# A change to a kernel

A Trainium2 kernel in raw Bass. Each change is traced through the code before it is run; then its result is given, and at the end why.

## The inputs

From the reference program:

~~~python
D_MODEL = 1024
BATCH = 1
SEQ = 512
DEPTH = 2
DEC_BATCH = 8
DEC_SEQ = 8
PAST_LEN = 2048
PAGE_SIZE = 128
N_EVEN = (DEPTH + 1) // 2
N_ODD = DEPTH // 2
EPS = 1e-6
CHUNK = 128
A_W = D_MODEL // 2
A_G = 4
A_C = A_W // A_G
B_W = D_MODEL // 2
HB = 8
NB = B_W // HB
W_LORA = 64
A_LORA = 64
G_LORA = 128
P_B = 3 * B_W + W_LORA + A_LORA + G_LORA
GN_EPS = 64e-5
C_W = D_MODEL // 2
NBLK = 8
BW = C_W // NBLK
CONV_W = 4
LRU_C = 8.0
H_D = 8
HD = 64
N_KV = 2
H_I = 8
D_I = 32
TOPK_MAX = 256
Q_BLOCK = 128
P_D = H_D * HD + 2 * N_KV * HD + H_I * D_I + D_I + H_I
ROPE_THETA = 500000.0
P_EVEN = 2 * A_W + P_B
P_ODD = 2 * C_W + P_D
MEM = 256
XH = 4
XHD = D_MODEL // XH
D_FF = ((8 * D_MODEL // 3 + 255) // 256) * 256
kernel_name = 'hybrid_gmlp_rwkv7_rglru_dsa_decode_step'
~~~

The reference program's inputs, by name, type and shape:

~~~text
x_prompt: float32 [1, 512, 1024]
x_sample: float32 [8, 8, 1024]
mem_prompt: float32 [1, 256, 1024]
state_rwkv: float32 [1, 8, 8, 64, 64]
state_rwkv_shift: float32 [1, 8, 1792]
state_lru_h: float32 [1, 8, 512]
state_lru_conv: float32 [1, 8, 3, 512]
cache_attn_k: float32 [1, 160, 128, 2, 64]
cache_attn_v: float32 [1, 160, 128, 2, 64]
cache_attn_kidx: float32 [1, 160, 128, 32]
cache_mem_k: float32 [2, 8, 256, 4, 256]
cache_mem_v: float32 [2, 8, 256, 4, 256]
page_table: int32 [8, 16]
norm_mix: float32 [2, 1024]
norm_x: float32 [2, 1024]
norm_mem: float32 [2, 1024]
norm_ffn: float32 [2, 1024]
norm_final: float32 [1024]
w_xq: float32 [2, 1024, 1024]
w_xk: float32 [2, 1024, 1024]
w_xv: float32 [2, 1024, 1024]
w_xo: float32 [2, 1024, 1024]
w_ff_gate: float32 [2, 1024, 2816]
w_ff_up: float32 [2, 1024, 2816]
w_ff_down: float32 [2, 2816, 1024]
e_w_in: float32 [1, 1024, 2816]
e_w_out: float32 [1, 1024, 1024]
a_ln_g: float32 [1, 512]
a_ln_b: float32 [1, 512]
a_ws: float32 [1, 4, 128, 128]
a_bs: float32 [1, 4, 128]
b_mu: float32 [1, 1792]
b_w0: float32 [1, 512]
b_wB: float32 [1, 64, 512]
b_a0: float32 [1, 512]
b_aB: float32 [1, 64, 512]
b_gB: float32 [1, 128, 512]
b_kk: float32 [1, 512]
b_ka: float32 [1, 512]
b_rk: float32 [1, 8, 64]
b_gn_g: float32 [1, 512]
b_gn_b: float32 [1, 512]
o_w_in: float32 [1, 1024, 2088]
o_w_out: float32 [1, 1024, 1024]
c_conv_w: float32 [1, 4, 512]
c_conv_b: float32 [1, 512]
c_wx: float32 [1, 8, 64, 64]
c_bx: float32 [1, 512]
c_wa: float32 [1, 8, 64, 64]
c_ba: float32 [1, 512]
c_lambda: float32 [1, 512]
~~~

## The kernel

This version passes the check below. Parts that the changes do not touch are left out, as marked.

~~~python
from contextlib import ExitStack
import numpy as np
import concourse.bass as bass
from concourse import mybir
ALU = mybir.AluOpType
ACT = mybir.ActivationFunctionType
F32 = mybir.dt.float32
I32 = mybir.dt.int32
F32R = mybir.dt.float32r
AX_X = mybir.AxisListType.X
ds = bass.ds
P = 128
D = 1024
KT = D // P
TP, NS, LS = 512, 8, 8
TS = NS * LS
T = TP + TS
HT = T // 2
# ... lines 19 to 28 left out
NCH, CH = 4, 128
RC = 64
NRC = TP // RC
LEVELS = 6
SLOTS = 4
SLOT = 1408
DECAY = float(np.exp(-0.5))
TOPK_P, TOPK_S = 128, 256
LK = PAST + LS
BIG = 1e30
# ... lines 39 to 45 stand in the diff
_n = 0
for _name, _w in (("mix0", 8), ("mix1", 8), ("x0", 8), ("x1", 8), ("mem0", 8), ("mem1", 8), ("ffn0", 8), ("ffn1", 8),
                  ("final", 8), ("ln_g", 4), ("ln_b", 4), ("mu", 14), ("w0", 4), ("a0", 4), ("k_k", 4), ("k_a", 4),
                  ("r_k", 4), ("gn_g", 4), ("gn_b", 4), ("conv_w", 16), ("conv_b", 4), ("bx", 4), ("ba", 4),
                  ("lam", 4)):
    PCOL[_name] = (_n, _w)
    _n += _w
NPAR = _n
def shape_constants():
    c = {}
# ... lines 56 to 90 left out
    c["spread"] = f(e)
# ... lines 92 to 100 left out
    c["seq_cols"] = f(np.broadcast_to((np.arange(64)[None, :] // LS == np.arange(NS)[:, None]).reshape(1, -1),
                                      (P, NS * 64)))
    c["seq_rows"] = f((i[:, None] % 64) // LS == np.arange(NS)[None, :])
    return c
def rotary(head, theta=500000.0):
# ... lines 106 to 108 left out
    pos = np.concatenate([np.arange(TP), np.tile(PAST + np.arange(LS), NS)]).astype(np.float32)
# ... lines 110 to 123 left out
class Chain:
# ... lines 125 to 131 left out
    def enter(self, i, per):
        self.base, self.per, self.k = self.n, per, 0
        self.n = i * per + self.base
    def leave(self, count):
        assert self.k == self.per, (self.k, self.per)
        self.n = self.base + count * self.per
# ... lines 138 to 140 left out
    def __init__(self, src, n_out, kt, per_out=1):
        self.src, self.n_out, self.kt, self.per_out = src, n_out, kt, per_out
# ... lines 143 to 157 left out
def build(nc, a, out):
# ... lines 159 to 161 left out
    def S(name):
        if name not in sems:
            sems[name] = ctx.enter_context(nc.semaphore(name))
        return sems[name]
    with ctx:
# ... lines 167 to 169 left out
        H = sb("H", KT * T)[:, :].rearrange("p (k t) -> p k t", k=KT)
        PJt = sb("PJ", EW_T * T)
        PJ = PJt[:, :].rearrange("p (k t) -> p k t", k=EW_T)
# ... lines 173 to 186 left out
        ps = ctx.enter_context(nc.psum_tensor("ps", [P, 8, 512], F32))
        def C(name):
            o, w = CCOL[name]
            return cst[:, o:o + w]
# ... lines 191 to 193 left out
        def two(ap):
            return ap.rearrange("p (a b) -> p a b", a=2)
        def pair(b):
            return ps[:, b:b + 2, 0:HT]
# ... lines 198 to 215 left out
        def weights_in(sp, g):
            src = a[g.src]
            w = g.kt * P
            for at, k, reps in g.steps():
                def body(it):
                    for j in range(k):
# ... lines 222 to 224 left out
                        sp.dma_start(ring[:, b % SLOTS, 0:w], src[it * SLOTS + (at + j)]).then_inc(S(f"slot{b % SLOTS}"), 16)
# ... lines 226 to 255 left out
        def take(dve, g, dst, add):
            for at, k, reps in g.steps():
                def body(it):
                    for j in range(k):
# ... lines 260 to 266 left out
                        if add:
                            nc.vector.tensor_tensor(d, pair(bank), d, ALU.add).then_inc(S("out_taken"), 1)
                        else:
                            nc.vector.tensor_copy(d, pair(bank)).then_inc(S("out_taken"), 1)
# ... lines 271 to 305 left out
        def high(act, g, it, c):
# ... lines 307 to 310 left out
            nc.scalar.activation(WH[:, c % 2, :], ring[:, b % SLOTS, 0:D], ACT.Copy).then_inc(S("w_high"), 1)
# ... lines 312 to 315 left out
        def split_high(act, g, ready=None, step=None):
            for c in range(2):
                high(act, g, 0, c)
            for k in range(KT):
                if ready:
                    ready(k)
                nc.scalar.activation(HH[:, k, :], H[:, k, :], ACT.Copy).then_inc(S("h_high"), 1)
# ... lines 323 to 337 left out
        def split_take(dve, g, dst=None, add=False, step=None):
            def take_one(it, c):
# ... lines 340 to 342 left out
                if add:
                    nc.vector.tensor_tensor(d, pair(bank), d, ALU.add).then_inc(S("out_taken"), 1)
                else:
                    nc.vector.tensor_copy(d, pair(bank)).then_inc(S("out_taken"), 1)
# ... lines 347 to 356 left out
        def norm_act(act, n, x_ready):
# ... lines 358 to 361 left out
            nc.scalar.activation(two(RMS), pair(4), ACT.Sqrt, bias=eps[:, 0:1], scale=1.0 / D).then_inc(S("norm_root"), 1)
# ... lines 363 to 369 left out
        def norm_dve(dve, n, x_ready, gain, link, g=None):
# ... lines 371 to 396 left out
        def bc(ap, n):
            return ap.unsqueeze(1).broadcast_to([ap.shape[0], n, ap.shape[1]])
        def a_act(act):
# ... lines 400 to 403 left out
            nc.scalar.activation(two(A_MU), pair(6), ACT.Sqrt, bias=eps[:, 0:1], scale=1.0 / AW).then_inc(S("a_root"), 1)
        def column_sums(pe, src, bank, lhsT, n=4):
# ... lines 406 to 431 left out
        def a_dve(dve, link):
# ... lines 433 to 453 left out
            nc.vector.tensor_tensor(H[:, 0:4, 0:TP], A_U[:, :, 0:TP], ps[:, 0:4, :], ALU.mult).then_inc(S("a_out"), 1)
# ... lines 455 to 459 left out
        KI, LC = PJ[:, 0:4, :], PJ[:, 4:8, :]
# ... lines 461 to 474 left out
        TM = carve(2048).rearrange("p (x q n) -> p x q n", x=4, q=4)
        ALt = carve(2560)
        AL = ALt.rearrange("p (l q n) -> p l q n", l=5, q=4)
        MTb, Mb, Yb, Gb, W1, Ub, Sb, AKK = (f4(carve(512)) for _ in range(8))
        ARt = carve(512).rearrange("p (q x n) -> p q x n", q=4, x=2)
        RDc = f4(carve(256))
        PC = carve(4)
        S0 = carve(NS * 256).rearrange("p (b q n) -> p b q n", b=NS, q=4)
        assert at[0] <= 13584, at
        W1b, Ub2, Vb2, Sbb = (f4(ALt[:, n * 512:(n + 1) * 512]) for n in range(4))
        def seqs(ap):
            return ap.rearrange("p k (b t) -> p k b t", b=NS)
        def b_pre_dve(dve, link):
# ... lines 488 to 502 left out
            nc.vector.tensor_copy(SHO[:, :, 0:1], PB[:, :, TP - 1:TP]).then_inc(S("b_shift"), 1)
            nc.vector.tensor_copy(SHO[:, :, 1:9], seqs(PB[:, :, TP:T])[:, :, :, LS - 1]).then_inc(S("b_shift"), 1)
# ... lines 505 to 509 left out
            for k in range(4):
                nc.vector.tensor_tensor_scan(LC[:, k, :], RESET, KD[:, k, :], 0.0, ALU.mult, ALU.add).then_inc(S("b_scan"), 1)
            dve.wait_ge(S("b_sig"), 10)
            dve.wait_ge(S("b_products"), 3)
            nc.vector.tensor_copy(GT, all_banks).then_inc(S("b_gate"), 1)
# ... lines 515 to 526 left out
            nc.vector.tensor_tensor(KD, LC, KD, ALU.subtract).then_inc(S("b_before"), 1)
# ... lines 528 to 534 left out
        all_banks = ps[:, :, 0:HT]
        def b_pre_act(act):
# ... lines 537 to 542 left out
            for k in range(4):
                nc.scalar.activation(two(KD[:, k, :]), pair(2 * k), ACT.Sigmoid, bias=G("w0", k)).then_inc(S("b_sig"), 1)
            act.wait_ge(S("b_products"), 2)
            for k in range(4):
                nc.scalar.activation(two(BI[:, k, :]), pair(2 * k), ACT.Sigmoid, bias=G("a0", k)).then_inc(S("b_sig"), 1)
# ... lines 548 to 552 left out
            nc.scalar.activation(RD, LC, ACT.Exp, scale=-1.0).then_inc(S("b_decay"), 1)
            act.wait_ge(S("b_decay"), 2)
            nc.scalar.activation(LC, LC, ACT.Exp).then_inc(S("b_decay"), 1)
# ... lines 556 to 580 left out
        def banks(b):
            return f4(ps[:, b, :])
        def spread(dst, src, mask=None):
            d = dst.rearrange("p q (h t) -> p q h t", h=2)
            s = src.unsqueeze(2).broadcast_to([P, 4, 2, 64])
            m = heads3.unsqueeze(1).broadcast_to([P, 4, 2, 64]) if mask is None else mask
            return nc.vector.tensor_tensor(d, s, m, ALU.mult)
# ... lines 588 to 600 left out
        def chunk_pe(pe, n, levels, sample):
# ... lines 602 to 618 left out
            for l in range(1, levels):
# ... lines 620 to 627 left out
                for s, qs in enumerate(STREAMS):
# ... lines 629 to 631 left out
                    for j, q in enumerate(range(4)[qs]):
# ... lines 633 to 635 left out
            mm4(6, TM[:, 0], MTb)
            mm4(7, AKK, TM[:, 3]).then_inc(S("c_w1mm"), 1)
# ... lines 638 to 641 left out
            for q in range(4):
                nc.tensor.matmul(banks(4)[:, q, :], W1[:, q, :], Sb[:, q, :], start=True, stop=False)
                mm = nc.tensor.matmul(banks(4)[:, q, :], MTb[:, q, :], Gb[:, q, :], start=False, stop=True)
# ... lines 645 to 647 left out
            for q in range(4):
                o = ps[:, 5, q * 64:(q + 1) * 64]
                nc.tensor.matmul(o, Sb[:, q, :], RDc[:, q, :], start=True, stop=False)
                nc.tensor.matmul(o, Ub[:, q, :], ARt[:, q, 0, :], start=False, stop=False)
                mm = nc.tensor.matmul(o, TM[:, 3, q, :], ARt[:, q, 1, :], start=False, stop=True)
            for q in range(4):
                nc.tensor.matmul(banks(7)[:, q, :], TM[:, 1, q, :], Ub[:, q, :], start=True, stop=False)
                mm = nc.tensor.matmul(banks(7)[:, q, :], TM[:, 2, q, :], TM[:, 3, q, :], start=False, stop=True)
            mm.then_inc(S("c_smm"), 1)
        def chunk_act(act, n, levels, sample):
            act.wait_ge(S("c_turned"), n + 1)
            nc.scalar.activation(TM.rearrange("p x q n -> p x (q n)"), ps[:, 0:4, :], ACT.Copy).then_inc(S("c_tm"), 1)
            for l in range(1, levels):
                for s, qs in enumerate(STREAMS):
                    act.wait_ge(S("c_ymm"), 2 * (5 * n + l) + (s - 1))
                    nc.scalar.activation(Yb[:, qs], stream(3 * s, s), ACT.Copy).then_inc(S("c_y"), 1)
            act.wait_ge(S("c_w1mm"), n + 1)
            nc.scalar.activation(W1, banks(6), ACT.Copy).then_inc(S("c_w1"), 1)
# ... lines 666 to 668 left out
            nc.scalar.activation(KD[:, :, ds(n * 64, 64)], ps[:, 5, 0:256].rearrange("p (q t) -> p q t", q=4),
                                 ACT.Copy).then_inc(S("c_yout"), 1)
        def chunk_pool(pool, n, levels, sample):
            pool.wait_ge(S("c_at"), n + 1)
            for l in range(1, levels):
                nc.gpsimd.tensor_tensor(AL[:, l - 1], AT4, bc(C(f"level{l}"), 4), ALU.mult).then_inc(S("c_level"), 1)
        AT4 = Ub
        def spread_x(x, n, k):
            spread(XB[:, x], (KD, BI, KI, V)[x][:, :, ds(n * 64 + 64 * k, 64)]).then_inc(S("c_spread"), 1)
        def chunk_rest(n, k):
            nc.vector.tensor_copy(RDc, RD[:, :, ds(n * 64 + 64 * k, 64)]).then_inc(S("c_spread"), 1)
            nc.vector.tensor_copy(PC, LC[:, :, ds(n * 64 + (64 * k + 63), 1)].rearrange("p q o -> p (q o)"))\
              .then_inc(S("c_spread"), 1)
        def chunk_dve(dve, n, levels, sample, link):
            strict, incl = (C("strict_s"), C("incl_s")) if sample else (C("strict"), C("incl"))
            dve.wait_ge(S("c_products"), n + 1)
            nc.vector.tensor_tensor(AT4, banks(4), bc(strict, 4), ALU.mult).then_inc(S("c_at"), 1)
            dve.wait_ge(S("c_at"), n + 1)
            link(nc.vector.tensor_tensor(MTb, AT4, bc(C("level0"), 4), ALU.mult))
            nc.vector.tensor_tensor(MTb, bc(C("ident"), 4), MTb, ALU.subtract).then_inc(S("c_mt0"), 1)
            nc.vector.tensor_tensor(AKK, banks(5), bc(strict, 4), ALU.mult).then_inc(S("c_masked"), 1)
            for x in range(2):
                nc.vector.tensor_tensor(ARt[:, :, x, :], banks(6)[:, :, 64 * x:64 * x + 64], bc(incl, 4), ALU.mult)\
                  .then_inc(S("c_masked"), 1)
            dve.wait_ge(S("c_mturned"), n + 1)
            nc.vector.tensor_copy(Mb, banks(7)).then_inc(S("c_m0"), 1)
            for l in range(1, levels):
                if not sample and 2 <= l < 6:
                    spread_x(l - 2, n, 1)
                for s, qs in enumerate(STREAMS):
# ... lines 699 to 702 left out
            nc.vector.tensor_copy(Gb, banks(7)).then_inc(S("c_g"), 1)
            if sample:
                return
            dve.wait_ge(S("c_umm"), n + 1)
            nc.vector.tensor_scalar(Ub, banks(4), -1.0, None, ALU.mult).then_inc(S("c_u"), 1)
            dve.wait_ge(S("c_smm"), n + 1)
            link(nc.vector.tensor_tensor(Sb, Sb, banks(7), ALU.add))
            link(nc.vector.tensor_tensor(Sb, Sb, PC.unsqueeze(2).broadcast_to([P, 4, P]), ALU.mult))
            chunk_rest(n, 1)
        def sample_state_pe(pe):
            pe.wait_ge(S("c_g"), NRC + 1)
            pe.wait_ge(S("c_w1"), NRC + 1)
# ... lines 715 to 766 stand in the diff
            flat = lambda v: v.rearrange("p k (a b) -> p (k a) b", a=2)
            link(nc.vector.scalar_tensor_tensor(flat(KD), all_banks, -1.0 / 64, flat(KD), ALU.mult, ALU.add))
            nc.vector.tensor_tensor(RD, KD, KD, ALU.mult).then_inc(S("b_ysq"), 1)
            dve.wait_ge(S("b_root"), 2)
            link(nc.vector.reciprocal(LC, LC))
            link(nc.vector.tensor_tensor(KD, KD, LC, ALU.mult))
            for k in range(4):
                link(nc.vector.tensor_scalar(KD[:, k, :], KD[:, k, :], G("gn_g", k), G("gn_b", k), ALU.mult, ALU.add))
            for k in range(4):
                nc.vector.scalar_tensor_tensor(LC[:, k, :], R[:, k, :], G("r_k", k), K[:, k, :], ALU.mult, ALU.mult)\
                  .then_inc(S("b_bonus"), 1)
            dve.wait_ge(S("b_products"), 7)
            link(nc.vector.tensor_tensor(flat(RD), all_banks, flat(V), ALU.mult))
            link(nc.vector.tensor_tensor(RD, RD, KD, ALU.add))
            nc.vector.tensor_tensor(RD, RD, GT, ALU.mult).then_inc(S("b_out"), 1)
        def b_post_pe(pe):
            pe.wait_ge(S("c_yout"), NRC + CREDIT)
            pe.wait_ge(S("s_state"), NS)
# ... lines 785 to 789 left out
            head_sums(LC).then_inc(S("b_products"), 1)
        def b_post_act(act):
            act.wait_ge(S("b_products"), 6)
            nc.scalar.activation(LC.rearrange("p k (a b) -> p (k a) b", a=2), all_banks, ACT.Sqrt, bias=eps[:, 1:2],
# ... lines 794 to 830 left out
        def memory_product(pe, g, keys):
            for at, k, reps in g.steps():
# ... lines 833 to 849 left out
                with pe.Fori(0, reps) as it:
# ... lines 851 to 864 left out
        def cross_pool(pool, l):
# ... lines 866 to 870 left out
            with pool.Fori(0, XH) as h:
                n = h + 4 * l
                pool.wait_ge(S("x_logits"), n + CREDIT)
                nc.gpsimd.tensor_copy(XQS, XQ[:, ds(h * 2, 2), 0:TP]).then_inc(S("x_q"), 1)
                for i in range(2):
                    pool.wait_ge(S("y_logits"), h * 2 + max(8 * l + i - 1, 0) + CREDIT)
                    for hh in range(XH):
                        q = XQ[:, 2 * hh:2 * hh + 2, ds(h * (2 * LS) + (TP + i * LS), LS)]
                        nc.gpsimd.tensor_copy(YQZ[i][:, 2 * hh:2 * hh + 2, LS * hh:LS * hh + LS], q).then_inc(S("y_q"), 1)
                pool.wait_ge(S("x_outmm"), n + CREDIT)
                nc.gpsimd.tensor_copy(XVS, MV[:, :, ds(h * XHD, XHD)]).then_inc(S("x_v"), 1)
        def cross_pe(pe, l):
            def x_logits(h, k):
                n = h + (4 * l + k)
                pe.wait_ge(S("x_q"), n + 1)
                pe.wait_ge(S("x_p"), n * 4 + CREDIT)
# ... lines 887 to 892 left out
            def y_logits(h, i):
# ... lines 894 to 896 left out
                pe.wait_ge(S("y_p"), m + CREDIT)
# ... lines 898 to 901 left out
                mm.then_inc(S("y_logits"), 1)
            def turn(h, last):
# ... lines 904 to 920 left out
                mm.then_inc(S("x_outmm"), 1)
# ... lines 922 to 943 left out
        def cross_dve(dve, l, link):
# ... lines 945 to 949 left out
            def y_maxima(h, i):
                m = h * 2 + (8 * l + i)
                dve.wait_ge(S("y_logits"), m + 1 + CREDIT)
# ... lines 953 to 955 left out
            def turn(h, last):
                n = h + 4 * l
                dve.wait_ge(S("x_p"), n * 4 + 4 + CREDIT)
# ... lines 959 to 967 left out
                for i in range(2):
                    m = h * 2 + (8 * l + i)
                    dve.wait_ge(S("y_p"), m + 1 + CREDIT)
# ... lines 971 to 976 left out
                for i in range(2):
# ... lines 978 to 980 left out
                    nc.vector.tensor_copy(H[:, :, ds(h * (2 * LS) + (TP + i * LS), LS)], o).then_inc(S("y_out"), 1)
# ... lines 982 to 987 left out
        def cross_act(act, l):
            def x_exp(h, k):
# ... lines 990 to 992 left out
                for i in range(4):
                    nc.scalar.activation(XP[:, i, :], ps[:, i // 2, (i % 2) * MEM:(i % 2 + 1) * MEM], ACT.Exp,
                                         bias=XST[:, 4 + i:5 + i], scale=XSC, accum_out=XST[:, 8 + i:9 + i])\
                      .then_inc(S("x_p"), 1)
            def y_exp(h, i):
                m = h * 2 + (8 * l + i)
                act.wait_ge(S("y_bias"), m + 1)
                nc.scalar.activation(YP[i], ps[0:32, 6, 0:MEM], ACT.Exp, bias=YST[:, 4 * i + 1:4 * i + 2], scale=XSC,
                                     accum_out=YST[:, 4 * i + 2:4 * i + 3]).then_inc(S("y_p"), 1)
            def turn(h, last):
# ... lines 1003 to 1006 left out
                act.wait_ge(S("x_outmm"), h + (4 * l + 1) + CREDIT)
# ... lines 1008 to 1016 left out
        def gate_step(act, g, l):
            def step(it, c):
                if c % 2 == 0:
                    nc.scalar.activation(two(SGt[:, c // 2 % 2, :]), pair(2 * ((g.o0 + c) % 2)), ACT.Silu).then_inc(S("silu"), 1)
# ... lines 1021 to 1037 left out
        Q1, K1, V1, QI, KW = PJ[:, 8:12, :], PJ[:, 12, :], PJ[:, 13, :], PJ[:, 14:16, :], PJ[:, 16, :]
# ... lines 1039 to 1047 left out
        def c_dve(dve, link):
            taken(G_OIN)(dve)
            dve.wait_ge(S("lru_in"), 16 * 3)
            nc.vector.tensor_copy(CO[:, :, 0:3], XI[:, :, TP - 3:TP]).then_inc(S("l_conv_out"), 1)
            for b in range(NS):
                nc.vector.tensor_copy(CO[:, :, 3 + 3 * b:6 + 3 * b], XI[:, :, TP + LS * b + LS - 3:TP + LS * b + LS])\
                  .then_inc(S("l_conv_out"), 1)
            for k in range(4):
                w = lambda j: G("conv_w", 4 * j + k)
                link(nc.vector.tensor_scalar(XC[:, k, :], XI[:, k, :], w(3), G("conv_b", k), ALU.mult, ALU.add))
                xs = XC[:, k, TP:T].rearrange("p (b t) -> p b t", b=NS)
                xi = XI[:, k, TP:T].rearrange("p (b t) -> p b t", b=NS)
                for j in (2, 1, 0):
                    d = 3 - j
                    for o, i in ((XC[:, k, d:TP], XI[:, k, 0:TP - d]), (xs[:, :, d:LS], xi[:, :, 0:LS - d]),
                                 (xs[:, :, 0:d], LCV[:, k, :, j:3])):
                        nc.vector.scalar_tensor_tensor(o, i, w(j), o, ALU.mult, ALU.add).then_inc(S("l_tap"), 1)
# ... lines 1065 to 1070 left out
            link(nc.vector.tensor_scalar(LR, LU, 2.0, None, ALU.add))
# ... lines 1072 to 1074 left out
            link(nc.vector.tensor_scalar(LP, LR, 1.0 / 17, 1.0 / 15, ALU.mult, ALU.add))
            for c in (13, 11, 9, 7, 5, 3, 1):
                link(nc.vector.tensor_tensor(LP, LP, LR, ALU.mult))
                link(nc.vector.tensor_scalar(LP, LP, 1.0 / c, None, ALU.add))
# ... lines 1079 to 1084 left out
            link(nc.vector.tensor_scalar(TM1, GA, -1.0, 1.0, ALU.mult, ALU.add))
# ... lines 1086 to 1091 left out
            first = seqs(GX[:, :, TP:T])[:, :, :, 0]
            afirst = seqs(CA[:, :, TP:T])[:, :, :, 0]
            link(nc.vector.tensor_tensor(LH0, LH0, afirst, ALU.mult))
            link(nc.vector.tensor_tensor(first, first, LH0, ALU.add))
            link(nc.vector.memset(afirst, 0.0))
            for k in range(4):
                link(nc.vector.tensor_tensor_scan(XC[:, k, :], CA[:, k, :], GX[:, k, :], 0.0, ALU.mult, ALU.add))
            nc.vector.tensor_copy(HO[:, :, 0:1], XC[:, :, TP - 1:TP]).then_inc(S("l_h_out"), 1)
            nc.vector.tensor_copy(HO[:, :, 1:9], seqs(XC[:, :, TP:T])[:, :, :, LS - 1]).then_inc(S("l_h_out"), 1)
            dve.wait_ge(S("l_decay"), 10)
            nc.vector.tensor_tensor(H[:, 0:4, :], XC, GP, ALU.mult).then_inc(S("l_out"), 1)
        def c_act(act):
            taken(G_OIN)(act)
            act.wait_ge(S("l_logs"), 1)
            nc.scalar.activation(LU, LU, ACT.Exp, scale=-1.0).then_inc(S("l_exp"), 1)
            for x, (dst, bias) in enumerate(((GX, "bx"), (GA, "ba"))):
                act.wait_ge(S("l_gates"), x + 1)
                for k in range(4):
                    nc.scalar.activation(two(dst[:, k, :]), pair(2 * k), ACT.Sigmoid, bias=G(bias, k)).then_inc(S("l_sig"), 1)
            act.wait_ge(S("l_logs"), 2)
            act.wait_ge(S("l_sig"), 8)
            for k in range(4):
                nc.scalar.activation(CA[:, k, :], GA[:, k, :], ACT.Exp, scale=LS8[:, k:k + 1]).then_inc(S("l_decay"), 1)
# ... lines 1115 to 1120 stand in the diff
        def c_pe(pe):
            pe.wait_ge(S("l_tap"), 36)
            for x in range(2):
                if x:
                    pe.wait_ge(S("l_sig"), 4)
                for k in range(4):
                    for h in range(2):
                        mm = nc.tensor.matmul(ps[:, 2 * k + h, 0:HT], WXA[:, x, k, :], XC[:, k, h * HT:(h + 1) * HT],
                                              start=True, stop=True)
                mm.then_inc(S("l_gates"), 1)
        ROT = H[:, 4:8, :]
        RT = PJ[:, 17:21, :]
# ... lines 1133 to 1155 left out
        QG = carve(512)
        DST = carve(16)
        assert at[0] <= 13600, at
        KS = [PJt[:, 2048 * i:2048 * (i + 1)] for i in range(2)]
        VS = [PMt[:, 2048 * i:2048 * (i + 1)].rearrange("p (g d) -> p g d", g=NPG) for i in range(2)]
        flat = lambda v: v.rearrange("p k (a b) -> p (k a) b", a=2)
        def d_rope_pe(pe):
            pe.wait_ge(S("l_sig"), 8)
            for k in range(4):
# ... lines 1165 to 1171 stand in the diff
                    mm = nc.tensor.matmul(ps[:, o + h, 0:HT], lhsT, src[:, h * HT:(h + 1) * HT], start=True, stop=True)
            mm.then_inc(S("d_rot"), 1)
            pe.wait_ge(S("d_roped"), 2)
            for h in range(2):
                mm = nc.tensor.matmul(ps[:, h, 0:HT], C("rotrep")[0:32, :], KW[0:32, h * HT:(h + 1) * HT], start=True, stop=True)
            mm.then_inc(S("d_rot"), 1)
            for j in range(4):
                nc.tensor.transpose(ps[:, 2, j * P:(j + 1) * P], V1[:, j * P:(j + 1) * P], C("ident"))
                nc.tensor.transpose(ps[:, 3, j * P:(j + 1) * P], KW[:, j * P:(j + 1) * P], C("ident"))
            for b in range(NS):
                nc.tensor.transpose(ps[0:LS, 4 + b // 4, (b % 4) * P:(b % 4 + 1) * P], V1[:, TP + b * LS:TP + (b + 1) * LS], C("ident"))
            nc.tensor.matmul(ps[0:TS, 6, 0:TS], C("spread")[32:40, :], KW[32:40, TP:T], start=True, stop=True)
            for h in range(8):
# ... lines 1185 to 1198 stand in the diff
            link(nc.vector.tensor_tensor(K1, K1, RT[:, 0, :], ALU.add))
            for k in range(2):
                link(nc.vector.tensor_tensor(two(RT[:, 1 + k, :]), pair(2 + 2 * k), two(ROT[:, 3, :]), ALU.mult))
            link(nc.vector.tensor_tensor(QI, QI, bc(ROT[:, 2, :], 2), ALU.mult))
            link(nc.vector.tensor_tensor(QI, QI, RT[:, 1:3, :], ALU.add))
            nc.vector.tensor_tensor(two(KR), pair(6), two(ROT[:, 2, :]), ALU.mult).then_inc(S("d_roped"), 1)
            dve.wait_ge(S("d_roped"), 2)
            dve.wait_ge(S("d_rot"), 3)
            link(nc.vector.tensor_tensor(two(RT[:, 0, :]), pair(0), two(ROT[:, 3, :]), ALU.mult))
            link(nc.vector.tensor_tensor(KR, KR, RT[:, 0, :], ALU.add))
            dve.wait_ge(S("d_rot"), 4)
# ... lines 1210 to 1215 left out
            nc.vector.scalar_tensor_tensor(WSA, ps[0:TS, 6, 0:TS], iw, C("same_t")[0:TS], ALU.mult, ALU.mult).then_inc(t, 1)
            nc.vector.tensor_copy(QIS, ps[0:32, 7, :].rearrange("p (h b t) -> p b h t", h=8, b=NS)).then_inc(t, 1)
            dve.wait_ge(t, 5)
            nc.vector.tensor_tensor(WSB, bc(WSA, NS), seq_cols[0:TS], ALU.mult).then_inc(t, 1)
            dve.wait_ge(t, 6)
        blocks = [(i, h) for i in range(1, 4) for h in range(8)]
        def d_score_pe(pe):
            pe.wait_ge(S("d_ready"), 6)
            for n, (i, h) in enumerate(blocks):
                if n >= 2:
                    pe.wait_ge(S("i_relu"), n - 1)
                r = slice(32 * (h % 4), 32 * (h % 4) + 32)
                nc.tensor.matmul(ps[:, n % 2, 0:(i + 1) * P], QI[r, h // 4, i * P:(i + 1) * P], KR[r, 0:(i + 1) * P],
                                 start=True, stop=True).then_inc(S("i_dot"), 1)
        def d_score_act(act):
            for n, (i, h) in enumerate(blocks):
# ... lines 1232 to 1235 left out
        def d_score_dve(dve, link):
            link(nc.vector.tensor_copy(MB[:, 0, 0:P], C("causal")))
            for n, (i, h) in enumerate(blocks):
# ... lines 1239 to 1241 left out
                if h:
                    dve.wait_ge(S("i_sum"), n)
                    ins = nc.vector.scalar_tensor_tensor(m, RL[n % 2][:, 0:w], WI[:, i, h:h + 1], m, ALU.mult, ALU.add)
# ... lines 1245 to 1247 left out
                if h == 7:
                    dve.wait_ge(S("i_sum"), n + 1)
                    link(nc.vector.tensor_tensor(MB[:, i, i * P:w], MB[:, i, i * P:w], C("causal"), ALU.add))
            with dve.Fori(0, TOPK_P // 8) as r:
# ... lines 1252 to 1259 left out
            for i in range(1, 4):
                m = MB[:, i, 0:(i + 1) * P]
                link(nc.vector.tensor_scalar(m, m, TAKEN, BIG, ALU.is_equal, ALU.mult))
                nc.vector.tensor_scalar(m, m, -BIG, None, ALU.add).then_inc(S("mask"), 1)
            dve.wait_ge(S("mask"), 3)
        def d_prompt_pool(pool):
            pool.wait_ge(S("d_ready"), 6)
            with pool.Fori(0, 4) as g:
                pool.wait_ge(S("p_logits"), g * 4 + CREDIT)
                nc.gpsimd.tensor_copy(QG, Q1[:, ds(g, 1), 0:TP].rearrange("p o t -> p (o t)")).then_inc(S("p_q"), 1)
        def d_prompt_pe(pe):
            def logits(g, i):
# ... lines 1272 to 1275 left out
                for v in range(2):
                    r = slice(64 * v, 64 * v + 64)
# ... lines 1278 to 1304 left out
        def d_prompt_dve(dve, link):
# ... lines 1306 to 1312 left out
            with dve.Fori(0, 4) as g:
                link.enter(g, 4 * 2)
                for i in range(4):
# ... lines 1316 to 1330 left out
                    dst = H[:, ds(g + 4, 1), i * P:w].rearrange("p o t -> p (o t)")
                    nc.vector.tensor_copy(dst, ps[:, 4, 0:P]).then_inc(S("p_out"), 1)
            link.leave(4)
            link(nc.vector.tensor_scalar(SS, SS, TAKEN, BIG, ALU.is_equal, ALU.mult))
            nc.vector.tensor_scalar(SS, SS, -BIG, None, ALU.add).then_inc(S("mask"), 1)
        def d_prompt_act(act):
            with act.Fori(0, 4) as g:
                for i in range(4):
# ... lines 1339 to 1345 left out
                    nc.scalar.activation(PTP[:, :, 0:w], ps[:, 2:4, 0:w], ACT.Copy).then_inc(S("p_pt"), 1)
        def pages_in(sp):
# ... lines 1348 to 1351 left out
            def ki(b, i, again):
                if again:
                    sp.wait_ge(S("t_chunk"), b * 5 + (5 * i - 5))
                for g in range(NPG):
                    sp.dma_start(KS[i][0:32, g * PAGE:(g + 1) * PAGE],
                                 a["pool_ki"][ds(page(b, i, g), 1)].rearrange("o d n -> (o d) n")).then_inc(S(f"pages{i}"), 16)
            def kv(b, i, again):
# ... lines 1359 to 1366 left out
                for g, pg in enumerate(numbers):
                    sp.dma_start(VS[i][:, g, :], a["pool_v"][ds(pg, 1)].rearrange("o n d -> (o n) d")).then_inc(S(f"pv{i}"), 16)
# ... lines 1369 to 1381 left out
        def d_index_pool(pool):
            nc.gpsimd.memset(WSs, 0.0).then_inc(S("zeroed"), 1)
            pool.wait_ge(S("zeroed"), 3)
            with pool.Fori(0, NS) as b:
# ... lines 1386 to 1388 left out
                nc.gpsimd.tensor_copy(KNb, KR[0:32, ds(b * LS + TP, LS)]).then_inc(S("t_copy"), 1)
                nc.gpsimd.tensor_copy(WSs[:, 0:TS], WSB[:, ds(b, 1), :].rearrange("p o t -> p (o t)")).then_inc(S("t_copy"), 1)
        def d_index_pe(pe):
            pe.wait_ge(S("i_relu"), len(blocks))
            def add(b, i, c, first):
# ... lines 1394 to 1396 left out
                nc.tensor.matmul(ps[:, 2 + c, 0:w], WSs, RL[k % 2][0:TS, 0:w], start=first, stop=True,
                                 skip_group_check=True).then_inc(S("t_sum"), 1)
# ... lines 1399 to 1435 left out
        def d_index_dve(dve, link):
            dve.wait_ge(S("t_sum"), 5 * NS + CREDIT)
            nc.vector.tensor_copy(SS[:, 0:PAST].rearrange("p (c n) -> p c n", c=4), ps[0:TS, 2:6, :]).then_inc(S("d_ready"), 1)
            nc.vector.tensor_tensor(SS[:, PAST:LK], ps[0:TS, 6, 0:LS], C("causal_n")[0:TS], ALU.add).then_inc(S("d_ready"), 1)
            dve.wait_ge(S("d_ready"), 8)
        def d_sample_pool(pool):
            nc.gpsimd.memset(QB, 0.0).then_inc(S("zeroed"), 1)
            pool.wait_ge(S("zeroed"), 4)
            with pool.Fori(0, NS) as b:
                pool.wait_ge(S("u_logits"), b + CREDIT)
                for v in range(2):
                    r = slice(64 * v, 64 * v + 64)
                    nc.gpsimd.tensor_copy(QB[r, 32 * v:32 * v + 32].rearrange("p (g t) -> p g t", g=4),
                                          Q1[r, :, ds(b * LS + TP, LS)]).then_inc(S("u_copy"), 1)
                nc.gpsimd.tensor_copy(MRb, C("mask_rows")[0:TS, ds(b * 64, 64)]).then_inc(S("u_copy"), 1)
                pool.wait_ge(S("u_outmm"), b + CREDIT)
                nc.gpsimd.tensor_copy(VNb, VN[:, ds(b, 1), :].rearrange("p o d -> p (o d)")).then_inc(S("u_copy"), 1)
# ... lines 1453 to 1488 left out
        def d_sample_dve(dve, link):
            st = lambda j, n=1: DST[0:TS, j:j + n]
            def maxima(b, k):
                dve.wait_ge(S("u_logits"), b + (k + 1) + CREDIT)
                nc.vector.tensor_reduce(st(0), ps[0:TS, 0:4, :], mybir.AxisListType.XY, ALU.max).then_inc(S("u_max"), 1)
                nc.vector.tensor_reduce(st(1), ps[0:TS, 4, 0:LS], AX_X, ALU.max).then_inc(S("u_max"), 1)
                dve.wait_ge(S("u_max"), b * 2 + (2 * k + 2))
                link(nc.vector.tensor_tensor(st(2), st(0), st(1), ALU.max))
                nc.vector.tensor_scalar(st(3), st(2), -0.125, None, ALU.mult).then_inc(S("u_bias"), 1)
            def rest(b, last):
# ... lines 1499 to 1501 left out
                nc.vector.tensor_scalar(ZS, ZS, st(7), None, ALU.mult).then_inc(S("u_normed"), 1)
# ... lines 1503 to 1534 left out
        def _(sp):
# ... lines 1536 to 1539 left out
            def cache_in(l):
# ... lines 1541 to 1545 left out
                for h in range(1, XH):
                    for i in range(2):
                        sp.wait_ge(S("y_logits"), h * 2 + (8 * l + i - 1) + CREDIT)
# ... lines 1549 to 1563 left out
        def _(pool):
            nc.gpsimd.memset(ones[:, :], 1.0).then_inc(S("consts_set"), 1)
            for name in CREDITED:
                pool.sem_inc(S(name), CREDIT)
            for j, v in enumerate((EPS, GN_EPS, 1e-12)):
# ... lines 1569 to 1572 left out
            for dst, name in ((WS, "ws"), (WSS, "wss"), (BS, "bs"), (BSS, "bss")):
                pool.dma_start(dst, a[name]).then_inc(S("a_in"), 16)
            for dst, name in ((LORA, "lora"), (SH0, "sh0"), (RESET, "reset"), (S0, "s0")):
                pool.dma_start(dst, a[name]).then_inc(S("b_in"), 16)
# ... lines 1577 to 1579 left out
            pool.dma_start(out["cv"], A_V[:, :, TP:T]).then_inc(S("cv_stored"), 16)
            with pool.Fori(0, NRC) as n:
# ... lines 1582 to 1585 left out
            pool.wait_ge(S("s_state"), NS)
            pool.dma_start(out["rs"], S0).then_inc(S("b_stored"), 16)
            for hh in range(2):
                r = slice(64 * hh, 64 * hh + 64)
                pool.dma_start(out["rp"][hh], Sb[r, :, r]).then_inc(S("b_stored"), 16)
            pool.wait_ge(S("b_stored"), 64)
            for l in range(2):
# ... lines 1593 to 1595 left out
                cross_pool(pool, l)
                pool.dma_start(out["mk"][l], MK).then_inc(S("m_stored"), 16)
                pool.dma_start(out["mv"][l], MV).then_inc(S("m_stored"), 16)
                pool.wait_ge(S("m_stored"), 32 * (l + 1))
                if l == 1:
                    break
                taken(G_OIN)(pool)
                for dst, name in ((WXA, "wxa"), (LH0, "lh0"), (LCV, "lcv")):
                    pool.dma_start(dst, a[name]).then_inc(S("lru_in"), 16)
                pool.dma_start(ROT, a["rot"]).then_inc(S("rotary_in"), 16)
# ... lines 1606 to 1611 stand in the diff
                pool.dma_start(out["k"], K1).then_inc(S("d_stored"), 16)
                pool.dma_start(out["ki"], KR[0:32]).then_inc(S("d_stored"), 16)
                d_index_pool(pool)
                d_prompt_pool(pool)
                d_sample_pool(pool)
                pool.wait_ge(S("c_stored"), 32)
                pool.wait_ge(S("d_stored"), 48)
                pool.wait_ge(S("u_out"), 2 * NS + CREDIT)
            normed(pool, 6)
            pool.dma_start(out["y"], H).then_inc(S("y_stored"), 16)
# ... lines 1622 to 1624 left out
        def _(pe):
# ... lines 1626 to 1633 left out
            with pe.Fori(0, NRC) as n:
# ... lines 1635 to 1664 left out
        def _(act):
# ... lines 1666 to 1671 left out
            with act.Fori(0, NRC) as n:
# ... lines 1673 to 1756 left out
def kernel(**i):
# ... lines 1758 to 1839 left out
    rows = lambda v: v.swapaxes(0, 1).reshape(-1, *v.shape[2:])
# ... lines 1841 to 1843 left out
    state = lambda s: s.reshape(2, 64, -1, 4, 64).transpose(2, 3, 0, 4, 1).reshape(1, -1, 8, 64, 64)
# ... lines 1845 to 1855 left out
~~~

## The check

Each version is built for the chip and then run in the instruction-level simulator with its race detector on. The run must end, and the outputs must be finite and agree with the reference within bounds. A version can fail by a data race, a semaphore race, a deadlock, NaN or inf, wrong values, a read of memory that it has not written, or a refusal by the build. The simulator fills memory that was never written with NaN and refuses most reads of bytes that still belong to an earlier tile.

## Change 1, to the kernel above

~~~diff
--- before.py
+++ after.py
@@ -39,7 +39,7 @@
 TAKEN = -3e38
 EW_T, OW_T = 22, 17
 CREDIT = 1
-CREDITED = ("c_yout", "s_read", "s_smm", "x_outmm", "y_logits", "x_p", "y_p",
+CREDITED = ("c_yout", "x_outmm", "y_logits", "x_p", "y_p",
             "y_out", "x_out", "x_turned", "silu", "p_logits", "p_masked", "p_pt", "p_out",
             "p_turned", "p_outmm", "t_sum", "u_outmm", "u_exp", "u_out", "u_turned", "u_logits", "x_logits")
 PCOL = {}
@@ -715,52 +715,71 @@
             for q in range(4):
                 nc.tensor.matmul(ps[:, q, 0:P], MTb[:, q, :], Gb[:, q, :], start=True, stop=True)
                 nc.tensor.matmul(ps[:, 4 + q, 0:64], TM[:, 3, q, :], ARt[:, q, 1, :], start=True, stop=True)
-            with pe.Fori(0, NS) as b:
-                pe.wait_ge(S("s_operands"), b * 2 + 2)
-                for q in range(4):
-                    nc.tensor.matmul(ps[:, q, 0:P], W1b[:, q, :], Sbb[:, q, :], start=False, stop=True,
-                                     skip_group_check=True)
-                    mm = nc.tensor.matmul(ps[:, 4 + q, ds(b * LS, LS)], Sbb[:, q, :], RDc[:, q, ds(b * LS, LS)],
-                                          start=False, stop=True, skip_group_check=True)
-                mm.then_inc(S("s_read"), 1)
+            with pe.Fori(0, NS // 2) as b2:
+                for i, (w, st) in enumerate(READ):
+                    b = b2 * 2
+                    pe.wait_ge(S("s_operands"), b * 2 + (2 * i + 2))
+                    for q in range(4):
+                        nc.tensor.matmul(ps[:, q, 0:P], w[:, q, :], st[:, q, :], start=False, stop=True,
+                                         skip_group_check=True)
+                        mm = nc.tensor.matmul(ps[:, 4 + q, ds(b * LS + i * LS, LS)], st[:, q, :], RDc[:, q, ds(b * LS + i * LS, LS)],
+                                              start=False, stop=True, skip_group_check=True)
+                    mm.then_inc(S("s_read"), 1)
             pe.wait_ge(S("c_u"), NRC + 1)
             for q in range(4):
                 mm = nc.tensor.matmul(ps[:, 4 + q, 0:64], Ub[:, q, :], ARt[:, q, 0, :], start=False, stop=True,
                                       skip_group_check=True)
             mm.then_inc(S("s_ymm"), 1)
-            with pe.Fori(0, NS) as b:
-                pe.wait_ge(S("s_rows"), b * 2 + 2)
-                for q in range(4):
-                    nc.tensor.matmul(banks(0)[:, q, :], TM[:, 1, q, :], Ub2[:, q, :], start=True, stop=False)
-                    mm = nc.tensor.matmul(banks(0)[:, q, :], TM[:, 2, q, :], Vb2[:, q, :], start=False, stop=True)
-                mm.then_inc(S("s_smm"), 1)
+            with pe.Fori(0, NS // 2) as b2:
+                for i, (u, v) in enumerate(WRITE):
+                    pe.wait_ge(S("s_rows"), b2 * 4 + (2 * i + 2))
+                    for q in range(4):
+                        nc.tensor.matmul(banks(i)[:, q, :], TM[:, 1, q, :], u[:, q, :], start=True, stop=False)
+                        mm = nc.tensor.matmul(banks(i)[:, q, :], TM[:, 2, q, :], v[:, q, :], start=False, stop=True)
+                    mm.then_inc(S("s_smm"), 1)
+        READ = [(W1b, Sbb), (Ub2, Vb2)]
+        WRITE = [(Ub2, Vb2), (W1b, Sbb)]
         def sample_state_dve(dve, link):
+            def operands(b, i):
+                w, st = READ[i]
+                m = seq_cols[:, ds(b + i, 1), :].broadcast_to([P, 8, 64])
+                nc.vector.tensor_tensor(w.rearrange("p q (h t) -> p (q h) t", h=2), W1.rearrange("p q (h t) -> p (q h) t", h=2),
+                                        m, ALU.mult).then_inc(S("s_operands"), 1)
+                spread(st, S0[:, ds(b + i, 1), :, :].rearrange("p o q n -> p (o q) n")).then_inc(S("s_operands"), 1)
+            def rows(b, i):
+                row = C("seq_rows")[:, ds(b + i, 1)]
+                for dst, src in zip(WRITE[i % 2], (Ub, TM[:, 3])):
+                    nc.vector.tensor_scalar(dst, src, row, None, ALU.mult).then_inc(S("s_rows"), 1)
+            def state(b, i):
+                dve.wait_ge(S("s_smm"), b + (i + 1))
+                sb_ = S0[:, ds(b + i, 1), :, :].rearrange("p o q n -> p (o q) n")
+                for hh in range(2):
+                    r = slice(64 * hh, 64 * hh + 64)
+                    link(nc.vector.tensor_tensor(sb_[r], sb_[r], banks(i)[r, :, 64 * hh:64 * hh + 64], ALU.add))
+                end = LC[:, :, ds(b * LS + (TP + LS - 1 + i * LS), 1)].broadcast_to([P, 4, 64])
+                nc.vector.tensor_tensor(sb_, sb_, end, ALU.mult).then_inc(S("s_state"), 1)
             dve.wait_ge(S("c_w1"), NRC + 1)
-            with dve.Fori(0, NS) as b:
-                dve.wait_ge(S("s_read"), b + CREDIT)
-                m = seq_cols[:, ds(b, 1), :].broadcast_to([P, 8, 64])
-                nc.vector.tensor_tensor(W1b.rearrange("p q (h t) -> p (q h) t", h=2), W1.rearrange("p q (h t) -> p (q h) t", h=2),
-                                        m, ALU.mult).then_inc(S("s_operands"), 1)
-                spread(Sbb, S0[:, ds(b, 1), :, :].rearrange("p o q n -> p (o q) n")).then_inc(S("s_operands"), 1)
-            dve.wait_ge(S("s_read"), NS + CREDIT)
+            for i in range(2):
+                operands(0, i)
+            with dve.Fori(1, NS // 2) as b2:
+                for i in range(2):
+                    dve.wait_ge(S("s_read"), b2 * 2 + (i - 1))
+                    operands(b2 * 2, i)
+            dve.wait_ge(S("s_read"), NS)
             nc.vector.tensor_scalar(Ub, ps[:, 0:4, 0:P], -1.0, None, ALU.mult).then_inc(S("c_u"), 1)
             dve.wait_ge(S("c_u"), NRC + 1)
+            rows(0, 0)
             dve.wait_ge(S("s_ymm"), 1)
             link(nc.vector.tensor_copy(KD[:, :, TP:T], ps[:, 4:8, 0:64]))
-            with dve.Fori(0, NS) as b:
-                link.enter(b, 2)
-                dve.wait_ge(S("s_smm"), b + CREDIT)
-                row = C("seq_rows")[:, ds(b, 1)]
-                nc.vector.tensor_scalar(Ub2, Ub, row, None, ALU.mult).then_inc(S("s_rows"), 1)
-                nc.vector.tensor_scalar(Vb2, TM[:, 3], row, None, ALU.mult).then_inc(S("s_rows"), 1)
-                dve.wait_ge(S("s_smm"), b + 1 + CREDIT)
-                sb_ = S0[:, ds(b, 1), :, :].rearrange("p o q n -> p (o q) n")
-                for hh in range(2):
-                    r = slice(64 * hh, 64 * hh + 64)
-                    link(nc.vector.tensor_tensor(sb_[r], sb_[r], banks(0)[r, :, 64 * hh:64 * hh + 64], ALU.add))
-                end = LC[:, :, ds(b * LS + (TP + LS - 1), 1)].broadcast_to([P, 4, 64])
-                nc.vector.tensor_tensor(sb_, sb_, end, ALU.mult).then_inc(S("s_state"), 1)
-            link.leave(NS)
+            with dve.Fori(0, NS // 2 - 1) as b2:
+                link.enter(b2, 4)
+                for i in range(2):
+                    rows(b2 * 2, i + 1)
+                    state(b2 * 2, i)
+            link.leave(NS // 2 - 1)
+            rows(NS - 2, 1)
+            state(NS - 2, 0)
+            state(NS - 2, 1)
         seq_cols = C("seq_cols").rearrange("p (b t) -> p b t", b=NS)
         def b_post_dve(dve, link):
             dve.wait_ge(S("b_products"), 5)
@@ -1115,6 +1134,8 @@
             act.wait_ge(S("l_decay"), 4)
             for k in range(4):
                 nc.scalar.activation(GA[:, k, :], GA[:, k, :], ACT.Tanh, scale=LS8[:, k:k + 1]).then_inc(S("l_decay"), 1)
+            act.wait_ge(S("d_rot"), 1)
+            nc.scalar.activation(flat(RT), all_banks, ACT.Copy).then_inc(S("q_roped"), 1)
             act.wait_ge(S("l_logs"), 3)
             nc.scalar.activation(GA, GA, ACT.Sqrt).then_inc(S("l_decay"), 1)
             nc.scalar.activation(GP, GP, ACT.Gelu_apprx_tanh).then_inc(S("l_decay"), 1)
@@ -1165,7 +1186,7 @@
                 for h in range(2):
                     mm = nc.tensor.matmul(ps[:, 2 * k + h, 0:HT], C("rot64"), Q1[:, k, h * HT:(h + 1) * HT], start=True, stop=True)
             mm.then_inc(S("d_rot"), 1)
-            pe.wait_ge(S("d_roped"), 1)
+            pe.wait_ge(S("q_roped"), 1)
             for o, lhsT, src in ((0, C("rot64"), K1), (2, C("rot32"), QI[:, 0, :]), (4, C("rot32"), QI[:, 1, :]),
                                  (6, C("rep32")[0:32, :], KW[0:32, :])):
                 for h in range(2):
@@ -1185,14 +1206,15 @@
                 mm = nc.tensor.matmul(ps[0:32, 7, h * TS:(h + 1) * TS], C("ident")[:, 32 * (h % 4):32 * (h % 4) + 32],
                                       QI[:, h // 4, TP:T], start=True, stop=True)
             mm.then_inc(S("d_rot"), 1)
+        def d_rope_pool(pool):
+            pool.wait_ge(S("rotary_in"), 16)
+            pool.wait_ge(S("q_roped"), 1)
+            nc.gpsimd.tensor_tensor(Q1, Q1, bc(ROT[:, 0, :], 4), ALU.mult).then_inc(S("q_roped"), 1)
+            nc.gpsimd.tensor_tensor(RT, RT, bc(ROT[:, 1, :], 4), ALU.mult).then_inc(S("q_roped"), 1)
+            pool.wait_ge(S("q_roped"), 3)
+            nc.gpsimd.tensor_tensor(Q1, Q1, RT, ALU.add).then_inc(S("d_roped"), 1)
         def d_rope_dve(dve, link):
             dve.wait_ge(S("rotary_in"), 16)
-            dve.wait_ge(S("d_rot"), 1)
-            for k in range(4):
-                link(nc.vector.tensor_tensor(two(RT[:, k, :]), pair(2 * k), two(ROT[:, 1, :]), ALU.mult))
-            link(nc.vector.tensor_tensor(Q1, Q1, bc(ROT[:, 0, :], 4), ALU.mult))
-            nc.vector.tensor_tensor(Q1, Q1, RT, ALU.add).then_inc(S("d_roped"), 1)
-            dve.wait_ge(S("d_roped"), 1)
             dve.wait_ge(S("d_rot"), 2)
             link(nc.vector.tensor_tensor(two(RT[:, 0, :]), pair(0), two(ROT[:, 1, :]), ALU.mult))
             link(nc.vector.tensor_tensor(K1, K1, ROT[:, 0, :], ALU.mult))
@@ -1606,6 +1628,7 @@
                 pool.wait_ge(S("l_conv_out"), 1 + NS)
                 pool.dma_start(out["conv"], CO).then_inc(S("c_stored"), 16)
                 pool.dma_start(out["v"], V1).then_inc(S("d_stored"), 16)
+                d_rope_pool(pool)
                 pool.wait_ge(S("l_h_out"), 2)
                 pool.dma_start(out["h"], HO).then_inc(S("c_stored"), 16)
                 pool.wait_ge(S("d_ready"), 6)
~~~

### Trace

1. The diff, in order.
 - `CREDITED` loses `s_read` and `s_smm`.
 - `sample_state_pe`: both loops unrolled by two over `READ` and `WRITE`; buffers W1b, Ub2, Vb2, Sbb; write-side results in banks 0 and 1.
 - `sample_state_dve`: `operands`, `rows`, `state`, with first and last sequences peeled; semaphores s_operands, s_read, s_rows, s_smm, s_state.
 - `c_act`: an ACT copy of all eight banks into RT, incrementing `q_roped`.
 - `d_rope_pe`: waits `q_roped` 1 in place of `d_roped` 1.
 - `d_rope_pool`: new; three Pool operations on Q1, RT and ROT, the last incrementing `d_roped`.
 - `d_rope_dve`: loses the query rotation and its waits on `d_rot` 1 and `d_roped` 1.
 - Pool program: calls `d_rope_pool` after the DMA of V1.

2. Read side, counts. Does the lost credit shift a wait? DVE issues `operands(0, 0)` and `operands(0, 1)`, giving s_operands 4. PE waits `b * 2 + (2 * i + 2)` with b = 2*b2: 2, 4 on the first trip, 6, 8 on the second, 14, 16 on the last. DVE trip b2=1 waits s_read 1 before refilling W1b/Sbb and 2 before refilling Ub2/Vb2. Trip 3 waits 5 and 6. Sequence 4 was the fifth read and used pair 0, so 5 is right, and 6 covers pair 1. The final wait is `s_read` 8 of 8. Closed by `dve.wait_ge(S("s_read"), b2 * 2 + (i - 1))`.

3. Do the four buffers still carry level masks when `operands(0, i)` writes them? They are views of ALt. DVE first waits `c_w1` NRC+1; ACT raises that after `c_w1mm`, which PE attaches after the level matmuls in its program. The Trainium skill states that MATMULs complete in program order, so the mask reads are over. Closed.

4. Write side, buffers. `rows(0, 0)` fills Ub2/Vb2 after s_read 8 and c_u, so all read matmuls are done and Ub is complete. Trip b2=0:
 - `rows(0, 1)` fills W1b/Sbb for sequence 1 (s_rows 4).
 - `state(0, 0)` waits s_smm 1 and reads bank 0.
 - `rows(0, 2)` refills Ub2/Vb2 for sequence 2 (s_rows 6); their reader was s_smm 1, already waited for.
 - `state(0, 1)` waits s_smm 2 and reads bank 1.
 Trip b2=1 starts with `rows(2, 1)`, refilling W1b/Sbb after s_smm 2. Trip 2 ends with s_rows 14 and state 5. The tail fills sequence 7 (16) and waits s_smm 7 and 8. PE waits `b2 * 4 + (2 * i + 2)`: 2, 4, then 14, 16. Buffers close.

5. Could PE overwrite bank 0 while DVE adds from it? Sequence 2's matmul needs s_rows 6, from `rows(0, 2)`, issued after both linked adds of `state(0, 0)`. The multiply that follows them touches only SBUF. Bank 1 needs s_rows 8, from `rows(2, 1)`, behind the adds of `state(0, 1)`. The wait inside `Chain` is left out, so its exact form is not judged; DVE is a strict FIFO and the counts place the adds first. Initially, banks 0 to 3 were read by the Ub operation, whose `c_u` PE waits for. `link.enter(b2, 4)` matches two states of two links. s_state totals 6 + 2 = 8. Slices: the last `end` index is 48 + 512 + 7 + 8 = 575, inside T = 576. No fault here.

6. ACT copy: `flat(RT)` has 8 runs of 288, matching `all_banks`. ACT waits `d_rot` 1, so all eight rotation results exist. ACT may read PSUM. PE then waits `q_roped` 1 before reusing banks 0 to 7. Can another increment meet that wait? Pool adds its two only after its own wait for 1, so the first is always ACT's. Can it deadlock? ACT needs `d_rot` 1, which needs `l_sig` 8, raised earlier by ACT itself. Closed. The copy now lands during `c_dve`; where GX, GA, CA and XC lie is in omitted lines, so overlap with PJ tiles 17 to 20 cannot be judged.

7. `d_rope_pool` itself. Operands are all SBUF, so GpSimd's ban from PSUM is not broken. Q1 is read by PE for `d_rot` 1, which precedes ACT's increment, so the Pool write to Q1 is ordered. ROT is covered by `rotary_in` 16. The two multiplies are awaited by `q_roped` 3 before the add. K1 and QI are other tiles. Closed for Q1.

8. Who else touches RT meanwhile? Pool rewrites all of RT (`nc.gpsimd.tensor_tensor(RT, RT, bc(ROT[:, 1, :], 4), ALU.mult)`) and then reads all of it in the add. DVE's program is now:
 - `dve.wait_ge(S("rotary_in"), 16)`
 - `dve.wait_ge(S("d_rot"), 2)`
 - `link(nc.vector.tensor_tensor(two(RT[:, 0, :]), pair(0), two(ROT[:, 1, :]), ALU.mult))`
 Does `d_rot` 2 imply Pool is finished? PE raises it after `pe.wait_ge(S("q_roped"), 1)`, satisfied by ACT alone. Pool starts from that same event. Pool and the PE-to-DVE path therefore run side by side.

9. Does an earlier DVE wait cover it? `c_dve` ends on `l_decay` 10, raised by ACT; ACT waits for nothing from Pool after its copy. The old `dve.wait_ge(S("d_roped"), 1)` is gone. The next `d_roped` wait on DVE is for 2, after the KR operation, hence after the writes to `RT[:, 0, :]` and to `RT[:, 1 + k, :]`. So RT slots 0, 1 and 2 have Pool read/write against DVE write with no ordering. If DVE comes first, the query product is corrupted, or K1 and QI take in query terms. Long DVE work in `c_dve` may let Pool finish in time, but elapsed time is not an order; the Trainium skill describes the engines as independent and unsynchronised access to one memory as a hazard.

10. Remaining semaphore: `d_roped` gets one increment from Pool and one from DVE. Both waits are for 2, needing both, so no ambiguity. The PE wait for 2 and later Q1 users are covered by it.

11. Weighing: the sequence-state double buffering closes on its counts. The rope change leaves RT shared by Pool and DVE with only ACT's increment behind both, and this missing edge exists on every schedule. The forecast is a data race on RT, at DVE's first write of `RT[:, 0, :]`. Wrong values would need the adverse timing.

Verdict before the run: it fails with a data race (chance of passing: 8 in 100).

### Result

The version failed with a data race.

~~~text
RaceCondition: Single-core race (core 0)
WRITE(PJ) without proper synchronization with prior op READ(PJ) which is Pool instruction #128, but this WRITE is only synchronized with Pool instructions through #117.
Prior Instruction I-3331 :  PL TensorTensor wait:S[q_roped]>=3 out=[dt.float32@PJ_set+4608:[[12672, 128], [1, 2304]]] in=[dt.float32@PJ_set+4608:[[12672, 128], [1, 2304]], dt.float32@PJ_set+9792:[[12672, 128], [1, 2304]]] op=AluOpType.add  update:S[d_roped]++1
Current Instruction I-12311 : DVE TensorTensor wait:S[d_rot]>=2 out=[dt.float32@PJ_set+9792:[[12672, 128], [1, 576]]] in=[dt.float32@ps_set:[[4096, 128], [512, 2], [1, 288]], dt.float32@H_set+2880:[[4608, 128], [1, 576]]] op=AluOpType.mult  update:S[vector_chain]++1
~~~

## Trying a fix

Steps 8 and 9 found it: DVE I-12311 writes `RT[:, 0, :]` (PJ+9792, 576 wide) while Pool #128, the `q_roped` 3 add, reads RT's 2304. DVE needs Pool's `d_roped` increment before its first RT write; that one wait also protects slots 1 and 2.

~~~diff
--- before.py
+++ after.py
@@ -1217,4 +1217,5 @@
             dve.wait_ge(S("rotary_in"), 16)
             dve.wait_ge(S("d_rot"), 2)
+            dve.wait_ge(S("d_roped"), 1)
             link(nc.vector.tensor_tensor(two(RT[:, 0, :]), pair(0), two(ROT[:, 1, :]), ALU.mult))
             link(nc.vector.tensor_tensor(K1, K1, ROT[:, 0, :], ALU.mult))
~~~

The first `d_roped` increment must be Pool's, because DVE's own follows the new wait in program order; Pool's add, and through `q_roped` 3 its multiplies, then precede every DVE write to RT. No cycle appears: Pool needs only ACT's copy and the rotary DMA, and ACT's copy needs `d_rot` 1. The query rotation stays on Pool. The remaining risk is a later fault hidden behind this one, such as reuse of RT in omitted lines. Chance of passing: 90 in 100.

The patched version passed the check.

The run confirms that DVE's wait for Pool's `d_roped` increment cures the fault; no chip ran it. It gives up the overlap of Pool's query rotation with DVE's key and index rotation. Separate scratch for slots 0 to 2 is another place to mend, unrun. "Pool needs only ACT's copy and the rotary DMA" is too narrow: `pool.wait_ge(S("l_conv_out"), 1 + NS)` also stands ahead of `d_rope_pool`.

## Why change 1 failed

The rule is that a write must be synchronised with every earlier read or write of the same bytes on another engine; a signal that releases both engines orders neither against the other. The message applies the first half to a write after a read, and the Trainium skill's overview calls unsynced concurrent access to the same memory a real hazard, so a chip could compute wrong values. Before the change, the query rotation's RT writes and its add ran on DVE itself, followed by `dve.wait_ge(S("d_roped"), 1)`.

The trace in hindsight. The forecast was right. Steps 8 and 9 decided it, and both hold: the `q_roped` wait ahead of `d_rot` 2 is met by ACT's increment alone, and the next `d_roped` wait on DVE comes after its first writes to RT slots 0, 1 and 2. The message confirms slot 0; the conflict on slots 1 and 2 follows from the printed lines but is not named in it. Step 5 left the inside of `Chain` open and step 6 the placement of GX, GA, CA and XC, both in left-out lines. The patched version keeps both places, so the simulator's check accepts them.

To carry over. When work moves from one engine to another and its waits are deleted with it, check every later user of the scratch buffer: a semaphore that releases both the new engine and the path to that user does not order the two.
